# A change to a kernel

A Trainium2 kernel in raw Bass. Each change is traced through the code before it is run; then its result is given, and at the end why.

## The inputs

From the reference program:

~~~python
D_MODEL = 1024
BATCH = 1
SEQ = 128
DEPTH = 2
DEC_BATCH = 1
DEC_SEQ = 512
PAST_LEN = 256
GRID_W = 64
HEAD_DIM = 64
N_Q_HEADS = 8
N_KV_HEADS = 2
GQA_GROUP = N_Q_HEADS // N_KV_HEADS
ATTN_WIDTH = N_Q_HEADS * HEAD_DIM
KV_WIDTH = N_KV_HEADS * HEAD_DIM
CONV_WIDTH = D_MODEL // 2
CONV_K = 3
POOL_WIDTH = D_MODEL // 2
POOL_WINDOWS = (2, 4, 8, 16)
POOL_GROUP = POOL_WIDTH // len(POOL_WINDOWS)
MIX_WIDTH = CONV_WIDTH + ATTN_WIDTH
EVEN_IN = 3 * CONV_WIDTH + ATTN_WIDTH + 2 * KV_WIDTH
ODD_IN = ATTN_WIDTH + 2 * KV_WIDTH + POOL_WIDTH
EVEN_SPLITS = (CONV_WIDTH, 2 * CONV_WIDTH, 3 * CONV_WIDTH, 3 * CONV_WIDTH + ATTN_WIDTH, 3 * CONV_WIDTH + ATTN_WIDTH + KV_WIDTH)
ODD_SPLITS = (ATTN_WIDTH, ATTN_WIDTH + KV_WIDTH, ATTN_WIDTH + 2 * KV_WIDTH)
Q_BLOCK = 128
WINDOW = 128
D_FF = 2816
N_EXPERTS = 8
TOP_K = 2
D_FF_EXPERT = 1024
ROPE_THETA = 10000.0
EPS = 1e-6
N_EVEN = (DEPTH + 1) // 2
N_ODD = DEPTH // 2
kernel_name = 'hybrid_flow_prefix_trunk'
~~~

The reference program's inputs, by name, type and shape:

~~~text
x_prompt: float32 [1, 128, 1024]
x_sample: float32 [1, 512, 1024]
cache_k: float32 [1, 2, 2, 256, 64]
cache_v: float32 [1, 2, 2, 256, 64]
c: float32 [1, 1024]
c_ctx: float32 [1024]
norm1: float32 [2, 1024]
norm2: float32 [2, 1024]
w_mod: float32 [2, 1024, 6144]
b_mod: float32 [2, 6144]
ev_w_in: float32 [1, 1024, 2304]
ev_conv: float32 [1, 3, 512]
ev_q_norm: float32 [1, 64]
ev_k_norm: float32 [1, 64]
ev_w_out: float32 [1, 1024, 1024]
od_w_in: float32 [1, 1024, 1280]
od_q_norm: float32 [1, 64]
od_k_norm: float32 [1, 64]
od_sink: float32 [1, 8]
od_pool_w: float32 [1, 4, 128, 128]
od_pool_scale: float32 [1, 512]
od_w_out: float32 [1, 1024, 1024]
ffn_w1: float32 [1, 1024, 2816]
ffn_w3: float32 [1, 1024, 2816]
ffn_w2: float32 [1, 2816, 1024]
moe_router: float32 [1, 1024, 8]
moe_router_b: float32 [1, 8]
moe_w1: float32 [1, 8, 1024, 1024]
moe_w3: float32 [1, 8, 1024, 1024]
moe_w2: float32 [1, 8, 1024, 1024]
~~~

## The kernel

This version passes the check below. Parts that the changes do not touch are left out, as marked.

~~~python
from contextlib import ExitStack
import concourse.bass as bass
from concourse import mybir
F32 = mybir.dt.float32
F32R = mybir.dt.float32r
I32 = mybir.dt.int32
U32 = mybir.dt.uint32
ALU = mybir.AluOpType
ACT = mybir.ActivationFunctionType
AX = mybir.AxisListType.X
P = 128
D = 1024
KT = D // P
LAT, CTX = 512, 128
TOK = LAT + CTX
TT = TOK // P
HALF = TOK // 2
PAST = 256
HD = 64
# ... lines 20 to 43 left out
KEYS = PAST + TOK
KEY_TILES = KEYS // P
UNITS = 10
CTX_UNITS = 8
# ... lines 48 to 53 left out
T_ATT = (18, 144)
# ... lines 55 to 68 left out
O_ATT = (5, 20)
# ... lines 70 to 78 left out
    out, at = {}, 0
# ... lines 80 to 98 left out
def attn_tiles(layer, u):
# ... lines 100 to 102 left out
    for t in range((PAST + LAT) // P):
# ... lines 104 to 106 left out
        else:
            masks = {b + o: m for o, m in ((-1, 0), (1, 1)) if 0 <= b + o < 4}
            out.append((t, max(b - 1, 0), min(b + 2, 4), masks))
    return out
def build(nc, xT_d, kept_d, mixer_d, route_d, iota_d, slots0_d, cond_d, condT_d, wsh_d, wmod_d, ws_d, y_d, newk_d, newv_d, rows_d, slots_d, gates_d):
    with ExitStack() as ctx:
        def sb(name, shape, dt=F32, scope=ctx):
            return scope.enter_context(nc.sbuf_tensor(name, shape, dt))
        def sem(name):
            return ctx.enter_context(nc.semaphore(name))
# ... lines 117 to 130 left out
        def tA(c, n=TOK):
            return tmpA[:, c * PADW:c * PADW + n]
        def tB(c, n=TOK):
            return tmpB[:, c * PADW:c * PADW + n]
        with ExitStack() as r:
            mod_first = [sb("mod_first0", [P, 8, D], F32, r)]
            with ExitStack() as r2:
                mod_first.append(sb("mod_first1", [P, 8, D], F32, r2))
        with ExitStack() as r:
            h_hi = sb("h_hi", [P, KT, TOK], F32R, r)
            h_lo = sb("h_lo", [P, KT, TOK], F32R, r)
        with ExitStack() as r:
            h32 = sb("h32", [P, KT, TOK], F32, r)
        with ExitStack() as r:
            sb("h_again", [P, 2 * KT * TOK], F32, r)
            with ExitStack() as r2:
                mix_hi = sb("mix_hi", [P, KT, TOK], F32R, r2)
                mix_lo = sb("mix_lo", [P, KT, TOK], F32R, r2)
                q = sb("q", [P, 4, TOK], F32, r2)
# ... lines 150 to 155 stand in the diff
                z_rot = sb("z_rot", [P, 2, LAT], F32, r2)
                rstd_wide = sb("rstd_wide", [P, TOK], F32, r2)
                sb("gap1", [P, KT * TOK - 2 * LAT - TOK], F32, r2)
                dump = sb("dump", [P, D], F32, r2)
            with ExitStack() as r2:
                fh_hi = sb("fh_hi", [P, 8, TOK], F32R, r2)
                fh_lo = sb("fh_lo", [P, 8, TOK], F32R, r2)
            with ExitStack() as r2:
                tok = sb("tok", [P, TT, D], F32, r2)
                six = sb("six", [P, 6, D], F32, r2)
                with ExitStack() as r3:
                    e_hl = sb("e_hl", [P, 8, 2 * CAP], F32R, r3)
                route = sb("route", [P, NROUTE], F32, r2)
                rt = sb("rt", [P, 12, TT * NE], F32, r2)
                rc = sb("rc", [P, 6, 20], F32, r2)
                size = sb("size", [P, 5, NE], F32, r2)
# ... lines 172 to 181 left out
        with ExitStack() as r:
            keysA = [sb(f"keysA{i}", [P, KEYS], F32R, r) for i in range(2)]
            keysB = [sb(f"keysB{i}", [P, KEYS], F32R, r) for i in range(2)]
            vals = [sb(f"vals{i}", [P, KEY_TILES, P], F32, r) for i in range(2)]
            qA = [sb(f"qA{i}", [P, 512], F32R, r) for i in range(2)]
            qB = [sb(f"qB{i}", [P, 512], F32R, r) for i in range(2)]
            probs = [sb(f"probs{i}", [P, 512], F32, r) for i in range(3)]
            masks_r = sb("masks_r", [P, 2, P], F32R, r)
            ident_r = sb("ident_r", [P, P], F32R, r)
            spread = sb("spread", [P, 5 * P], F32, r)
            den_row = sb("den_row", [P, 2, P], F32, r)
# ... lines 193 to 205 left out
        rows, gate_rows, y = six[:, 0:2], six[:, 2:4], six[:, 4:6]
# ... lines 207 to 215 left out
        rowmax = sb("rowmax", [P, 2, 4])
# ... lines 217 to 231 left out
        pp = [ctx.enter_context(nc.psum_tensor(f"pp{i}", [P, 1024], F32)) for i in range(2)]
        pm = ctx.enter_context(nc.psum_tensor("pm", [P, 1024], F32))
        popr = ctx.enter_context(nc.psum_tensor("popr", [P, 1024], F32))
        po, prow = popr[:, 0:512], popr[:, 512:1024]
        kept_in, mixer_in, route_in, pool_moved = (sem(n) for n in ("kept_in", "mixer_in", "route_in", "pool_moved"))
        slab_in = [sem(f"slab_in{i}") for i in range(4)]
        mod_in = [sem(f"mod_in{i}") for i in range(2)]
        w_hi_done, w_lo_done = sem("w_hi_done"), sem("w_lo_done")
        mod_first_in = [sem(f"mod_first_in{i}") for i in range(4)]
        sh_in = [sem(f"sh_in{i}") for i in range(len(SHIFT_PARTS))]
        x_halves = [sem(f"x_half{i}") for i in range(2)]
        condT_in, root_turned, condT_ready, sh_done, sh_row, sh_turned = (sem(n) for n in ("condT_in", "root_turned", "condT_ready", "sh_done", "sh_row", "sh_turned"))
        cond_in, cond_ready, mod_used, mod_kept = (sem(n) for n in ("cond_in", "cond_ready", "mod_used", "mod_kept"))
        tile_done = sem("tile_done")
        tile_free = [sem(f"tile_free{i}") for i in range(2)]
        pm_done, pm_free, po_done, po_free = sem("pm_done"), sem("pm_free"), sem("po_done"), sem("po_free")
        sq_ready, sq_used, scaled, h_hi_done, h_ready = (sem(n) for n in ("sq_ready", "sq_used", "scaled", "h_hi_done", "h_ready"))
        prod_hi, prod_lo = sem("prod_hi"), sem("prod_lo")
        zsq_ready, sums_done, root_ready, rstd_ready, spread_done, rotated, k_hi_done = (sem(n) for n in (
            "zsq_ready", "sums_done", "root_ready", "rstd_ready", "spread_done", "rotated", "k_hi_done"))
        pooled, pool_hi, pads_zero = sem("pooled"), sem("pool_hi"), sem("pads_zero")
        pool_step, cached_ready, keys_ready, q_hi_done, q_lo_done, max_ready, max_turned, max_in, sink_in = (sem(n) for n in (
            "pool_step", "cached_ready", "keys_ready", "q_hi_done", "q_lo_done", "max_ready", "max_turned", "max_in", "sink_in"))
        scores_done, exp_done, values_done, inverse_done, out_ready, out_hi_done, out_kept = (sem(n) for n in (
# ... lines 256 to 262 stand in the diff
            sem(n) for n in ("onehot_ready", "from_found", "from_kept", "to_kept", "dve_step"))
        rows_in, rows_out, x_out, turned = (sem(n) for n in ("rows_in", "rows_out", "x_out", "turned"))
        slots_set, meta_ready, meta_out, slots_in = (sem(n) for n in ("slots_set", "meta_ready", "meta_out", "slots_in"))
        gates_out, gates_in, gates_ready = (sem(n) for n in ("gates_out", "gates_in", "gates_ready"))
        g_hi_done, out_done, y_kept, e_turned = (sem(n) for n in ("g_hi_done", "out_done", "y_kept", "e_turned"))
        copied, silu_done, gated = sem("copied"), sem("silu_done"), sem("gated")
        low_copied, low_added = sem("low_copied"), sem("low_added")
# ... lines 270 to 274 left out
        pieces = ((0, HALF, 0), (HALF, LAT, 0), (LAT, TOK, 1))
# ... lines 276 to 283 left out
        def taken(eng, t, it=0, step=0):
            eng.wait_ge(tile_free[t % 2], half(t, it, step) + 1)
# ... lines 286 to 320 left out
        def unit_rows(u):
            g = u % 2
            return slice(g * HD, g * HD + HD), slice((1 - g) * HD, (1 - g) * HD + HD)
        def unit_q(u, i):
            rows, _ = unit_rows(u)
            if u >= CTX_UNITS:
                return q[rows, :, LAT:TOK]
            return q[rows, bass.ds(i + u // 2, 1), 0:LAT].rearrange("p a (b n) -> p (a b) n", b=4)
        def unit_mix(buf, u, i):
            rows, _ = unit_rows(u)
            if u >= CTX_UNITS:
                return buf[rows, 0:4, LAT:TOK]
            return buf[rows, bass.ds(i + u // 2, 1), 0:LAT].rearrange("p a (b n) -> p (a b) n", b=4)
        def blocks(a):
# ... lines 335 to 346 stand in the diff
        def key_step(l, u, k=0):
            return STEPS * l + (6 * u + k if u <= CTX_UNITS else 6 * CTX_UNITS + u - CTX_UNITS + k)
        @block.sync
        def _(sp):
            sp.dma_start(kept[:], kept_d).then_inc(kept_in, 16)
            sp.dma_start(condT[:], condT_d).then_inc(condT_in, 16)
            def load_scale(b):
# ... lines 354 to 388 left out
            sp.wait_ge(tile_done, T_X)
# ... lines 390 to 416 left out
        def _(pool):
# ... lines 418 to 441 left out
            def attention(l):
                G = nc.gpsimd
                pool.wait_ge(tile_done, T_ATT[l])
                pool.wait_ge(mixer_in, 16)
                for g in range(2):
                    rows, others = unit_rows(g)
                    kc = mx("kc", l * PAST, PAST)[rows]
                    alone(G.tensor_copy(keysA[g][rows, 0:PAST], kc))
                    alone(G.tensor_tensor(keysA[g][others, 0:PAST], kc, keysA[g][rows, 0:PAST].bitcast(F32), ALU.subtract))
                    if g == 0:
                        if l == 1:
                            alone(G.tensor_copy(masks_r[:, 0], mx("mprev")))
                            alone(G.tensor_copy(masks_r[:, 1], mx("mnext")))
                        G.tensor_copy(ident_r[:], ident).then_inc(cached_ready, 1)
                    alone(G.tensor_copy(keysB[g][0:HD, 0:PAST], kc))
                    alone(G.memset(keysB[g][HD:HD + 1].bitcast(F32), -1.0))
                    alone(G.memset(vals[g][:, :, others], 1.0))
                    alone(G.tensor_copy(vals[g][:, 0:PAST // P, rows],
                                        mx("vc", l * PAST, PAST).rearrange("p (t n) -> p t n", n=P)[:, :, rows]))
                    alone(G.memset(den_row[HD:HD + 1, g, others], 1.0))
                    G.memset(den_row[HD:HD + 1, g, rows], 0.0).then_inc(out_kept, 1)
                    pool.wait_ge(out_kept, (UNITS + 2) * l + g + 1)
                pool.wait_ge(cached_ready, l + 1)
                def unit(u, nu, i):
                    n, out = UNITS * l + u + 1, blocks(att_out(u)[unit_rows(u)[0]])
                    pool.wait_ge(out_ready, i * 2 + n)
                    pool.wait_ge(out_kept, i * 2 + ((UNITS + 2) * l + u + 2))
                    G.tensor_copy(unit_mix(mix_hi, u, i), out).then_inc(out_hi_done, 1)
                    pool.wait_ge(out_hi_done, i * 2 + n)
                    G.tensor_tensor(unit_mix(mix_lo, u, i), out, unit_mix(mix_hi, u, i).bitcast(F32), ALU.subtract
                                    ).then_inc(out_kept, 1)
                units(pool, unit)
            load_mods(1, 9)
            attention(0)
            for n in range(4):
                load_mods(9 + n, 10 + n)
                squares(1, range(2 * n, min(2 * n + 2, KT - 1)))
            load_mods(13, (2 * NMOD - MOD_FIRST) // 2)
# ... lines 480 to 489 left out
            nc.gpsimd.tensor_tensor(modraw[1][:], modraw[1][:], modraw[0][:], ALU.subtract).then_inc(gates_ready, 1)
            attention(1)
            squares(3, range(KT - 1))
            pool.wait_ge(tile_done, T_OUT[1] + 8)
# ... lines 494 to 496 left out
            def take_turn():
                nc.gpsimd.tensor_tensor(turn[:], ident[:, 0:1], ident[:, 0:1], ALU.mult).then_inc(turned, 1)
# ... lines 499 to 502 left out
            def next_rows(j):
                pool.wait_ge(turned, j * 2 + 1)
                pool.wait_ge(tile_done, j * ITEM_TILES + T_W13)
# ... lines 506 to 544 left out
        def _(pe):
            mm = nc.tensor.matmul
            def tile_slot(t, it, step):
                if t >= 2 or step:
                    pe.wait_ge(tile_free[t % 2], half(t, it, step))
                return pp[t % 2]
# ... lines 551 to 663 left out
            def sums(l, n):
# ... lines 665 to 671 left out
                mm(po, mx("rot"), norm_row(n)[:, 0:LAT], start=True, stop=True).then_inc(po_done, 1)
            def spread_out(l, n):
                pe.wait_ge(rstd_ready, 5 * l + n + 1)
                pe.wait_ge(po_free, O_ROT[l] + n + 1)
# ... lines 676 to 679 left out
            def pool_product(g):
# ... lines 681 to 683 left out
                for a, b, x in pieces:
                    at = a + (8 if x == 0 else CTX0 - LAT)
                    last = mm(pm[:, at_bank(a, b)], mx("poolw", g * P, P), tB((g + 1) % 2, PADW)[:, at:at + b - a],
# ... lines 687 to 693 left out
                last.then_inc(pm_done, 1)
            def attention(l):
                pe.wait_ge(cached_ready, l + 1)
                pe.wait_ge(k_hi_done, 2 * l + 1)
                pe.wait_ge(keys_ready, 2 * l + 1)
                def max_scores(u, b, i):
                    if b == 0:
# ... lines 701 to 712 stand in the diff
                        pe.wait_ge(max_in, i * 2 + (UNITS * l + u))
                    for b in range(4):
                        last = mm(prow[0:1, b * P:(b + 1) * P], rowmax_r[:, u % 2, b:b + 1], ident_r[:], start=True, stop=True)
                    last.then_inc(max_turned, 1)
                def scores(u, k, i):
                    t, b0, b1, masks = attn_tiles(l, u)[k]
                    x = key_step(l, u, k)
                    at, keys = slice(b0 * P, b1 * P), slice(t * P, (t + 1) * P)
                    bank = pm[:, x % 2 * 512:x % 2 * 512 + 512]
                    if k >= 2:
# ... lines 723 to 732 stand in the diff
                def values(u, k, i):
# ... lines 734 to 760 stand in the diff
                    max_scores(0, b, 0)
                pe.wait_ge(rotated, 5 * l + 5)
                turn_max(0, 0)
                pe.wait_ge(pm_free, M_V[l] + 1)
                pe.wait_ge(key_rows_in, l + 1)
                pe.wait_ge(k_hi_done, 2 * l + 2)
# ... lines 767 to 772 stand in the diff
                else:
                    pe.wait_ge(pm_free, M_NORM[3])
                def attended(kt):
                    if kt == 0:
                        pe.wait_ge(out_kept, (UNITS + 2) * (l + 1))
                slab(S_OUT[l], T_OUT[l], mix_hi, mix_lo, ready=attended, order=(4, 5, 6, 7, 0, 1, 2, 3))
                for n in range(1, 4):
                    slab(S_OUT[l] + n, T_OUT[l] + 2 * n, mix_hi, mix_lo)
            def ffn():
                s, t, p = S_FFN, T_FFN, P_FFN
                for n, hidden in enumerate(FFN_PARTS):
                    if n == 0:
                        slab(s, t, h_hi, h_lo, ready=h_written(1))
                        slab(s + 1, t + 2, h_hi, h_lo)
                    with pe.Fori(int(n == 0), hidden // 2) as i:
# ... lines 788 to 795 left out
            def routing():
# ... lines 797 to 803 left out
                def token_major(t):
# ... lines 805 to 807 left out
                    last.then_inc(tile_done, 1)
# ... lines 809 to 824 left out
            def residual_rows():
                for t in range(TT):
# ... lines 827 to 829 left out
                    last.then_inc(tile_done, 1)
            def experts():
# ... lines 832 to 837 left out
                def gather(j, x, t):
# ... lines 839 to 844 left out
                    last.then_inc(tile_done, 1)
                def gather_small(j, x, t):
# ... lines 847 to 850 left out
                    last.then_inc(tile_done, 1)
                def small_item(j, last):
                    def hidden(i, w):
# ... lines 854 to 862 left out
                        ins.then_inc(tile_done, 2)
# ... lines 864 to 896 left out
                def large_item(j):
                    for c in range(8):
                        for m in range(2):
# ... lines 900 to 910 left out
                            for kt in range(KT):
                                a = (slice(None), kt, slice(m * P, m * P + P))
                                both = g_hl[:, kt].rearrange("p x n -> p (x n)")
# ... lines 914 to 922 left out
                    for n in range(4):
# ... lines 924 to 927 left out
                        for sl, (s0, m) in enumerate(SLOT_TILES):
                            if n >= 2:
                                pe.wait_ge(y_kept, j * 8 + (2 * n - 3 + sl))
                            for f in range(8):
# ... lines 932 to 937 left out
                                else:
                                    both = e_hl[:, f, s0:s0 + P]
# ... lines 940 to 967 left out
        def _(act):
# ... lines 969 to 1010 left out
            def copy_tile(t, dst):
                act.wait_ge(tile_done, t + 1)
                A(two(dst), banks(pp[t % 2]), ACT.Copy).then_inc(tile_free[t % 2], 1)
            def project_in(l):
                s, t = S_IN[l], T_IN[l]
                if l == 1:
                    act.wait_ge(pads_zero, 2)
                    for n in range(2):
                        if n:
                            hi(s + 1)
                        for c in range(2):
# ... lines 1022 to 1024 left out
                            act.wait_ge(tile_done, t + c + 1)
# ... lines 1026 to 1028 left out
                            ins.then_inc(tile_free[(t + c) % 2], 1)
                        s, t = s + 1, t + 2
                else:
                    for n in range(2):
# ... lines 1033 to 1037 left out
                        for c in range(2):
                            taken(act, t + 4 + c)
                            A(mix_hi[:, 4 + 2 * n + c], tB(c), ACT.Copy).then_inc(prod_hi, 1)
# ... lines 1041 to 1062 left out
            def keep_norm_tile(l, n):
                t = norm_tile(l, n)
                act.wait_ge(tile_done, t + 1)
                if n >= 2:
                    act.wait_ge(sums_done, 5 * l + n - 1)
                A(two(z_sq[:, n % 2]), banks(pp[t % 2]), ACT.Square, scale=HD ** -0.5).then_inc(zsq_ready, 1)
                A(two(norm_row(n)), banks(pp[t % 2]), ACT.Copy, scale=kp("gain", 2 * l + (n == 2), 1)).then_inc(tile_free[t % 2], 1)
            def square_root(l, n):
                act.wait_ge(sums_done, 5 * l + n + 1)
                A(root[:].rearrange("p t h -> p (t h)"), prow[:, 0:2 * TT], ACT.Sqrt, bias=eps[:]).then_inc(root_ready, 1)
            def pool_hi_part(g):
                act.wait_ge(pm_done, M_POOL + g + 1)
                A(two(mix_hi[:, 4 + g]), banks(pm), ACT.Copy, scale=kp("pscale", g, 1)).then_inc(pool_hi, 1)
            def qk_norm(l):
                act.wait_ge(tile_done, T_ATT[l])
                act.wait_ge(rotated, 5 * l + 3)
                def key_hi(g):
                    rows, _ = unit_rows(g)
                    A(keysA[g][rows, PAST:KEYS], k[rows], ACT.Copy).then_inc(k_hi_done, 1)
                key_hi(0)
                q_hi(l, 0, 0)
                key_hi(1)
                for g in range(2):
                    last = A(keysB[g][0:HD, PAST:KEYS], k[unit_rows(g)[0]], ACT.Copy)
                last.then_inc(key_rows_in, 1)
                act.wait_ge(pm_done, M_V[l] + 1)
                for g in range(2):
                    rows, _ = unit_rows(g)
                    last = A(vals[g][:, PAST // P:, rows], pm[:, 0:TOK].rearrange("p (t n) -> p t n", n=P)[:, :, rows], ACT.Copy)
                last.then_inc(pm_free, 1)
                act.dma_start(newk_d[l], k[:, LAT:TOK]).then_inc(kv_out, 16)
                taken(act, T_IN[l] + 2 * S_QKV[l] + 5)
# ... lines 1095 to 1106 stand in the diff
                        for b in range(parts):
                            at = slice(b * 512 // parts, (b + 1) * 512 // parts)
                            last = A(tA(u % 2, 512)[HD:HD + 1, at], row[:, at].bitcast(F32), ACT.Exp,
                                     bias=sinkcur[HD:HD + 1, u % 2, b:b + 1], scale=-SCALE)
                        last.then_inc(sink_in, 1)
                def exps(u, k, i):
                    _, b0, b1, _ = attn_tiles(l, u)[k]
                    x = key_step(l, u, k)
                    act.wait_ge(scores_done, i * 12 + (x + 1))
                    if x >= 3 and k >= 3:
                        act.wait_ge(values_done, i * 12 + (x - 2))
                    A(probs[x % 3][:, b0 * P:b1 * P], pm[:, x % 2 * 512 + b0 * P:x % 2 * 512 + b1 * P], ACT.Exp, scale=SCALE
                      ).then_inc(exp_done, 1)
                def unit(u, nu, i):
                    for k in range(len(attn_tiles(l, u))):
# ... lines 1122 to 1136 stand in the diff
                    if S_OUT[l] + n + 1 < S_MOE:
                        hi(S_OUT[l] + n + 1)
                    squares(2 * l + 1, 2 * n - 2, 2 * n - 1)
            def ffn():
                act.wait_ge(kv_out, 32)
                s, t, p = S_FFN, T_FFN, P_FFN
                for hidden in FFN_PARTS:
                    hi(s + 1)
                    with act.Fori(0, hidden // 2) as i:
                        for c in range(2):
                            act.wait_ge(tile_done, i * 4 + (t + c + 1))
                            A(two(tA(c)), banks(pp[(t + c) % 2]), ACT.Silu).then_inc(tile_free[(t + c) % 2], 1)
                        hi(s + 2, i, 2, 4)
                        for c in range(2):
                            taken(act, t + 2 + c, i, 4)
                            A(fh_hi[:, bass.ds(i * 2 + c, 1)], tB(c).unsqueeze(1), ACT.Copy).then_inc(prod_hi, 1)
# ... lines 1153 to 1159 left out
            def routing():
                act.wait_ge(pm_done, M_LOGIT + 1)
                A(two(tB(1))[0:NE], banks(pm)[0:NE], ACT.Copy).then_inc(pm_free, 1)
                for t in range(TT):
                    act.wait_ge(tile_done, T_TOK + t + 1)
                    A(tok[:, t], pp[(T_TOK + t) % 2][:, :], ACT.Copy).then_inc(tile_free[(T_TOK + t) % 2], 1)
# ... lines 1166 to 1168 left out
                for t in range(TT):
                    act.wait_ge(tile_done, T_X + t + 1)
                    A(x_rows[:, t], pp[(T_X + t) % 2][:, :], ACT.Copy).then_inc(tile_free[(T_X + t) % 2], 1)
            def hi_item(j, c):
# ... lines 1173 to 1175 left out
                A(w_hi[c0 % 3][:], raw[c0 % 4][:], ACT.Copy).then_inc(w_hi_done, 1)
            def experts():
                def turned(x, t, j):
                    act.wait_ge(tile_done, j * ITEM_TILES + (t + 1))
                    A(gathered_view(0, x), gather_banks(pp[t % 2]), ACT.Copy).then_inc(g_hi_done, 1)
                def small_item(j, last):
                    def hidden_hi(i):
                        act.wait_ge(e_turned, j * 4 + (i + 1))
                        A(e_hi[:, 2 * i:2 * i + 2, 0:SMALL], turned_bank(i).rearrange("p (m n) -> p m n", m=2), ACT.Copy).then_inc(prod_hi, 2)
                    for i in range(4):
                        t = T_W13 + 4 * i
                        if i:
                            act.wait_ge(tile_done, j * ITEM_TILES + t)
# ... lines 1189 to 1191 left out
                        act.wait_ge(tile_done, j * ITEM_TILES + (t + 2))
                        hi_item(j, 2 * i + 3)
                        A(tA(i % 2, SLAB), pp[0][:, 0:SLAB], ACT.Silu).then_inc(tile_free[0], 2)
                    hidden_hi(2)
                    for n in range(4):
                        if n < 2 or not last:
                            if n:
                                act.wait_ge(out_done, j * 8 + 2 * n)
                            else:
                                act.wait_ge(tile_done, j * ITEM_TILES + T_W13 + 16)
# ... lines 1202 to 1209 left out
                def large_item(j):
                    A(tok_root[:], zero[:], ACT.Silu)
                    for i in range(4):
                        t = T_W13 + 4 * i
                        if i:
                            act.wait_ge(tile_done, j * ITEM_TILES + t)
                            hi_item(j, 2 * i + 2)
                        for m in range(2):
                            if i:
                                act.wait_ge(gated, j * 8 + (2 * i + m - 1))
                            act.wait_ge(tile_done, j * ITEM_TILES + (t + m + 1))
                            A(tA(m, CAP), hidden_parts(0, m)[1], ACT.Copy).then_inc(copied, 1)
                        for m in range(2):
                            act.wait_ge(tile_free[m], half(t + m, j, ITEM_TILES) + 1)
                            A(tA(m, CAP), tA(m, CAP), ACT.Silu).then_inc(silu_done, 1)
                        if i:
                            for m in range(2):
                                A(e_hi[:, 2 * i - 2 + m], tB(m, CAP), ACT.Copy).then_inc(prod_hi, 1)
# ... lines 1228 to 1281 left out
        def _(dve):
# ... lines 1283 to 1356 left out
            def conv(n):
# ... lines 1358 to 1369 left out
                for c in range(2):
# ... lines 1371 to 1377 left out
                    dve.wait_ge(tile_done, t + 4 + c + 1)
                    V.tensor_tensor(two(tB(c)), banks(pp[(t + c) % 2]), two(y), ALU.mult).then_inc(tile_free[(t + c) % 2], 1)
                for c in range(2):
                    g = 2 * n + c
                    dve.wait_ge(prod_hi, g + 1)
                    V.tensor_tensor(mix_lo[:, 4 + g], tB(c), mix_hi[:, 4 + g].bitcast(F32), ALU.subtract).then_inc(prod_lo, 1)
            def pool_tile(g):
# ... lines 1385 to 1399 left out
                V.scalar_tensor_tensor(out[:, 8:CTX0 + CTX], src[:, 8:CTX0 + CTX], 1.0 / w, x[:, 8:CTX0 + CTX], ALU.mult,
                                       ALU.subtract).then_inc(pooled, 1)
            def pool_lo(g):
                dve.wait_ge(pool_hi, g + 1)
                V.scalar_tensor_tensor(two(mix_lo[:, 4 + g]), banks(pm), kp("pscale", g, 1), two(mix_hi[:, 4 + g].bitcast(F32)),
                                       ALU.mult, ALU.subtract).then_inc(pm_free, 1)
            def project_in(l):
# ... lines 1407 to 1423 left out
                V.memset(tA(0, PADW), 0.0).then_inc(pads_zero, 1)
                V.memset(tA(1, PADW), 0.0).then_inc(pads_zero, 1)
# ... lines 1426 to 1442 left out
            def rotate(l, n):
# ... lines 1444 to 1446 left out
                V.tensor_copy(rstd_wide[:].rearrange("p (x n) -> p x n", n=HD),
                              rstd[:].rearrange("p t h -> p (t h)").unsqueeze(2).to_broadcast([P, 2 * TT, HD])).then_inc(rstd_ready, 1)
                dve.wait_ge(po_done, 5 * l + n + 1)
                V.tensor_tensor(b, po, mx("sin"), ALU.mult).then_inc(po_free, 1)
# ... lines 1451 to 1453 left out
                V.tensor_tensor(z[:, 0:LAT], a, po, ALU.mult)
                V.tensor_tensor(z[:, LAT:TOK], z[:, LAT:TOK], prow[:, P:2 * P], ALU.mult).then_inc(rotated, 1)
            def key_lo(l, g):
                rows, others = unit_rows(g)
                dve.wait_ge(k_hi_done, 2 * l + g + 1)
                V.tensor_tensor(keysA[g][others, PAST:KEYS], k[rows], keysA[g][rows, PAST:KEYS].bitcast(F32), ALU.subtract
                                ).then_inc(keys_ready, 1)
            def qk_norm(l):
                t = T_ATT[l] - 1
                dve.wait_ge(tile_done, t + 1)
                V.tensor_copy(two(v[:]), banks(pp[t % 2])).then_inc(tile_free[t % 2], 1)
                key_lo(l, 0)
            def attention(l):
                dve.wait_ge(rotated, 5 * l + 5)
# ... lines 1468 to 1474 stand in the diff
                        t = T_ATT[l] + 4 * u + b
# ... lines 1476 to 1481 stand in the diff
                    if l == 0:
                        V.tensor_copy(rowmax_r[:, u % 2], rowmax[:, u % 2]).then_inc(max_ready, 1)
                        return
                    own, scaled_own = (a[:, head(u, i)] for a in (kp("sink"), sink8))
                    if u < CTX_UNITS:
                        own, scaled_own = own.to_broadcast([P, 4]), scaled_own.to_broadcast([P, 4])
                    V.tensor_copy(sinkcur[:, u % 2], own)
                    V.tensor_tensor(rowmax_r[:, u % 2], rowmax[:, u % 2], scaled_own, ALU.max).then_inc(max_ready, 1)
                def out(u, i):
                    rows, others = unit_rows(u)
                    dve.wait_ge(po_free, i * 2 + (O_ATT[l] + u + 1))
                    V.reciprocal(spread[rows, 0:512], att_out(u)[others]).then_inc(inverse_done, 1)
                    dve.wait_ge(inverse_done, i * 2 + (UNITS * l + u + 1))
                    V.tensor_tensor(att_out(u)[rows], att_out(u)[rows], spread[rows, 0:512], ALU.mult).then_inc(out_ready, 1)
                def prepare(u, i):
                    q_lo(u, i)
                    maxima(u, i)
                    keep_maxima(u, i)
                prepare(0, 0)
                key_lo(l, 1)
                for u in (1, 2):
                    prepare(u, 0)
                with dve.Fori(0, 2) as i:
# ... lines 1505 to 1514 stand in the diff
                    last = V.scalar_tensor_tensor(xT[:, d, a:b], pp[t % 2][:, at_bank(a, b)], modv[:, gate + d, x:x + 1], xT[:, d, a:b],
                                                  ALU.mult, ALU.add)
                last.then_inc(tile_free[t % 2], 1)
            def project_out(l):
                dve.wait_ge(po_free, O_ATT[l] + UNITS)
                for n in range(4):
# ... lines 1521 to 1527 left out
            def ffn():
                s, t, p, m = S_FFN, T_FFN, P_FFN, 40
                for part, hidden in enumerate(FFN_PARTS):
                    spare = 1 if part == 0 else 2
                    with dve.Fori(0, hidden // 2) as i:
# ... lines 1533 to 1536 left out
                        for c in range(2):
                            taken(dve, t + c, i, 4)
                            dve.wait_ge(tile_done, i * 4 + (t + 2 + c + 1))
                            V.tensor_tensor(two(tB(c)), banks(pp[(t + c) % 2]), two(tA(c)), ALU.mult).then_inc(tile_free[(t + c) % 2], 1)
                        for c in range(2):
                            dve.wait_ge(prod_hi, i * 2 + (p + c + 1))
                            at = (slice(None), bass.ds(i * 2 + c, 1))
                            V.tensor_tensor(fh_lo[at], tB(c).unsqueeze(1), fh_hi[at].bitcast(F32), ALU.subtract).then_inc(prod_lo, 1)
# ... lines 1545 to 1554 left out
            def lo_item(j, c):
                c0 = c % ITEM_SLABS
                dve.wait_ge(w_hi_done, slabs_done(j, c))
                V.tensor_tensor(w_lo[c0 % 3][:], raw[c0 % 4][:], w_hi[c0 % 3][:].bitcast(F32), ALU.subtract).then_inc(w_lo_done, 1)
            def routing():
                def row(i):
# ... lines 1561 to 1589 left out
                V.tensor_tensor(col(4), col(1), col(0), ALU.subtract).then_inc(gap_ready, 1)
                V.tensor_tensor(row(11), row(2), row(3), ALU.add).then_inc(mask_ready, 1)
# ... lines 1592 to 1787 left out
def shape_constants():
# ... lines 1789 to 1800 left out
    rows = np.repeat(np.arange(LAT // 64, dtype=f), 64)
# ... lines 1802 to 1833 left out
def lay_out(x):
# ... lines 1835 to 1856 left out
    at = 0
# ... lines 1858 to 1878 left out
    def rows(a):
# ... lines 1880 to 1916 left out
~~~

## The check

Each version is built for the chip and then run in the instruction-level simulator with its race detector on. The run must end, and the outputs must be finite and agree with the reference within bounds. A version can fail by a data race, a semaphore race, a deadlock, NaN or inf, wrong values, a read of memory that it has not written, or a refusal by the build. The simulator fills memory that was never written with NaN and refuses most reads of bytes that still belong to an earlier tile.

## Change 1, to the kernel above

~~~diff
--- before.py
+++ after.py
@@ -150,6 +150,11 @@
                 k = sb("k", [P, TOK], F32, r2)
                 v = sb("v", [P, TOK], F32, r2)
             with ExitStack() as r2:
+                sb("under_k", [P, 2 * KT * TOK + 4 * TOK], F32, r2)
+                q_over_k = sb("q_over_k", [P, LAT], F32R, r2)
+                sb("k_rest", [P, CTX], F32, r2)
+                q_over_v = sb("q_over_v", [P, LAT], F32R, r2)
+            with ExitStack() as r2:
                 z_sq = sb("z_sq", [P, 2, TOK], F32, r2)
                 dump_in = sb("dump_in", [P, D], F32, r2)
                 sb("gap0", [P, KT * TOK - 2 * TOK - D], F32, r2)
@@ -256,7 +261,7 @@
             "scores_done", "exp_done", "values_done", "inverse_done", "out_ready", "out_hi_done", "out_kept"))
         kv_out = sem("kv_out")
         gap_ready, gap_exp, mask_ready, routed = (sem(n) for n in ("gap_ready", "gap_exp", "mask_ready", "routed"))
-        key_rows_in = sem("key_rows_in")
+        key_rows_in, dens_in = sem("key_rows_in"), sem("dens_in")
         eps_set = sem("eps_set")
         tok_rstd_wide, tok_rstd_out = sem("tok_rstd_wide"), sem("tok_rstd_out")
         onehot_ready, from_found, from_kept, to_kept, dve_step = (
@@ -335,12 +340,18 @@
             return a.rearrange("p (b n) -> p b n", b=4)
         def att_out(u):
             return tB(u % 2, 512)
+        def q_top(u):
+            return q_over_k[:] if u == UNITS - 1 else qA[u % 2][:]
+        def q_low(u):
+            return q_over_v[:] if u == UNITS - 1 else qB[u % 2][:]
+        def values_bank(u):
+            return prow if u == UNITS - 1 else po
         def units(eng, unit):
             with eng.Fori(0, 3) as i:
                 unit(0, 1, i)
                 unit(1, 2, i)
-            for u in range(6, UNITS):
-                unit(u, u + 1 if u + 1 < UNITS else None, 0)
+            unit(6, 7, 0)
+            unit(7, None, 0)
         def head(u, i):
             g = u % 2
             return slice(4 * g, 4 * g + 4) if u >= CTX_UNITS else bass.ds(i + (4 * g + u // 2), 1)
@@ -701,12 +712,20 @@
                         pe.wait_ge(q_hi_done, i * 4 + 2 * (UNITS * l + u + 1))
                     out, at = tile_slot(T_ATT[l] + 4 * u + b, i, 8), 0
                     for k0, n, mask in attn_blocks(l, u)[b]:
-                        last = mm(out[:, at:at + n], qA[u % 2][:, b * P:(b + 1) * P], keysA[u % 2][:, k0:k0 + n],
+                        last = mm(out[:, at:at + n], q_top(u)[:, b * P:(b + 1) * P], keysA[u % 2][:, k0:k0 + n],
                                   start=True, stop=mask is None)
                         if mask is not None:
                             last = mm(out[:, at:at + n], ident_r[:], masks_r[:, mask], start=False, stop=True)
                         at += n
                     last.then_inc(tile_done, 1)
+                def max_context(u):
+                    pe.wait_ge(q_hi_done, 2 * (UNITS * l + u + 1))
+                    t = T_ATT[l] + 4 * u + (u - CTX_UNITS)
+                    out = tile_slot(t, 0, 0)
+                    for b in range(4):
+                        last = mm(out[:, b * P:(b + 1) * P], q_top(u)[:, b * P:(b + 1) * P], keysA[u % 2][:, PAST + LAT:KEYS],
+                                  start=True, stop=True)
+                    last.then_inc(tile_done, 4)
                 def turn_max(u, i):
                     pe.wait_ge(max_ready, i * 2 + (UNITS * l + u + 1))
                     if l or u:
@@ -723,10 +742,10 @@
                         pe.wait_ge(exp_done, i * 12 + (x - 1))
                     if k == 0:
                         pe.wait_ge(q_lo_done, i * 2 + (UNITS * l + u + 1))
-                    mm(bank[:, at], keysA[u % 2][:, keys], qA[u % 2][:, at], start=True, stop=False)
+                    mm(bank[:, at], keysA[u % 2][:, keys], q_top(u)[:, at], start=True, stop=False)
                     if k == 0:
                         pe.wait_ge(max_in, i * 2 + (UNITS * l + u + 1))
-                    last = mm(bank[:, at], keysB[u % 2][0:HD + 1, keys], qB[u % 2][0:HD + 1, at], start=False, stop=not masks)
+                    last = mm(bank[:, at], keysB[u % 2][0:HD + 1, keys], q_low(u)[0:HD + 1, at], start=False, stop=not masks)
                     for n, (b, m) in enumerate(masks.items()):
                         last = mm(bank[:, b * P:(b + 1) * P], ident_r[:], masks_r[:, m], start=False, stop=n == len(masks) - 1)
                     last.then_inc(scores_done, 1)
@@ -734,27 +753,40 @@
                     tiles = attn_tiles(l, u)
                     t, b0, b1, _ = tiles[k]
                     x = key_step(l, u, k)
+                    out = values_bank(u)
                     if k == 0:
-                        pe.wait_ge(po_free, i * 2 + (O_ATT[l] + u))
+                        if u < UNITS - 1:
+                            pe.wait_ge(po_free, i * 2 + (O_ATT[l] + u))
                         if l == 1:
                             pe.wait_ge(sink_in, i * 2 + (u + 1))
-                            mm(po, den_row[HD:HD + 1, u % 2], tA(u % 2, 512)[HD:HD + 1], start=True, stop=False)
+                            mm(out, den_row[HD:HD + 1, u % 2], tA(u % 2, 512)[HD:HD + 1], start=True, stop=False)
                     pe.wait_ge(exp_done, i * 12 + (x + 1))
                     at = slice(b0 * P, b1 * P)
-                    mm(po[:, at], vals[u % 2][:, t], probs[x % 3][:, at], start=k == 0 and l == 0, stop=k == len(tiles) - 1
+                    mm(out[:, at], vals[u % 2][:, t], probs[x % 3][:, at], start=k == 0 and l == 0, stop=k == len(tiles) - 1
                        ).then_inc(values_done, 1)
                 def unit(u, nu, i):
                     n = len(attn_tiles(l, u))
-                    for k in range(max(n, 5)):
-                        if k < n:
-                            scores(u, k, i)
-                            if k:
-                                values(u, k - 1, i)
+                    for k in range(n):
+                        scores(u, k, i)
+                        if k:
+                            values(u, k - 1, i)
                         if nu is not None and 1 <= k <= 4:
                             max_scores(nu, k - 1, i)
+                        if nu is None and k == 1:
+                            max_context(CTX_UNITS)
+                        if nu is None and k == 4:
+                            max_context(CTX_UNITS + 1)
+                            turn_max(CTX_UNITS, 0)
                     if nu is not None:
                         turn_max(nu, i)
                     values(u, n - 1, i)
+                    if nu is None:
+                        turn_max(CTX_UNITS + 1, 0)
+                def context():
+                    for u in (CTX_UNITS, CTX_UNITS + 1):
+                        scores(u, 0, 0)
+                    for u in (CTX_UNITS, CTX_UNITS + 1):
+                        values(u, 0, 0)
                 for b in range(4):
                     if b == 2:
                         turn_values(l)
@@ -767,6 +799,7 @@
                 pe.wait_ge(keys_ready, 2 * l + 2)
                 pe.wait_ge(out_kept, (UNITS + 2) * l + 2)
                 units(pe, unit)
+                context()
             def project_out(l):
                 if l == 0:
                     pe.wait_ge(prod_lo, P_FFN)
@@ -1095,12 +1128,16 @@
                 act.dma_start(newv_d[l], v[:, LAT:TOK]).then_inc(kv_out, 16)
             def q_hi(l, u, i):
                 for half_rows in (slice(0, HD), slice(HD, P)):
-                    A(blocks(qA[u % 2][half_rows]), unit_q(u, i), ACT.Copy).then_inc(q_hi_done, 1)
+                    A(blocks(q_top(u)[half_rows]), unit_q(u, i), ACT.Copy).then_inc(q_hi_done, 1)
             def attention(l):
                 def max_row(u, i):
                     act.wait_ge(max_turned, i * 2 + (UNITS * l + u + 1))
-                    row = qB[u % 2][HD:HD + 1]
+                    row = q_low(u)[HD:HD + 1]
                     A(row, prow[0:1, :], ACT.Copy).then_inc(max_in, 1)
+                    if l == 1 and u != CTX_UNITS:
+                        sink_row(u, i)
+                def sink_row(u, i):
+                    row = q_low(u)[HD:HD + 1]
                     if l == 1:
                         act.wait_ge(max_in, i * 2 + (UNITS * l + u + 1))
                         parts = 4 if u >= CTX_UNITS else 1
@@ -1122,15 +1159,36 @@
                         exps(u, k, i)
                         if nu is not None and k == 0:
                             q_hi(l, nu, i)
+                        if nu is None and k in (0, 2):
+                            q_hi(l, CTX_UNITS + k // 2, 0)
+                        if nu is None and k == 4:
+                            max_row(CTX_UNITS, 0)
                     if nu is not None:
                         max_row(nu, i)
+                    else:
+                        sink_row(CTX_UNITS, 0)
+                        max_row(CTX_UNITS + 1, 0)
                     last = key_step(l, u, len(attn_tiles(l, u)) - 1)
                     act.wait_ge(values_done, i * 12 + (last + 1))
                     act.wait_ge(out_kept, i * 2 + ((UNITS + 2) * l + u + 1))
                     A(att_out(u), po, ACT.Copy).then_inc(po_free, 1)
+                def context():
+                    for u in (CTX_UNITS, CTX_UNITS + 1):
+                        exps(u, 0, 0)
+                    act.wait_ge(out_kept, (UNITS + 2) * l + CTX_UNITS + 1)
+                    for u in (CTX_UNITS, CTX_UNITS + 1):
+                        rows, others = unit_rows(u)
+                        act.wait_ge(values_done, key_step(l, u) + 1)
+                        A(probs[2][rows], values_bank(u)[others], ACT.Copy).then_inc(dens_in, 1)
+                    for u in (CTX_UNITS, CTX_UNITS + 1):
+                        rows, others = unit_rows(u)
+                        A(att_out(CTX_UNITS)[rows], values_bank(u)[rows], ACT.Copy).then_inc(po_free, 1)
+                    act.wait_ge(out_ready, UNITS * (l + 1))
+                    A(mix_hi[:, 0:4, LAT:TOK], blocks(att_out(CTX_UNITS)), ACT.Copy).then_inc(out_hi_done, 2)
                 max_row(0, 0)
                 act.wait_ge(rotated, 5 * l + 5)
                 units(act, unit)
+                context()
             def project_out(l):
                 hi(S_OUT[l] + 1)
                 for n in range(1, 4):
@@ -1468,7 +1526,7 @@
                 def q_lo(u, i):
                     rows, _ = unit_rows(u)
                     dve.wait_ge(q_hi_done, i * 4 + 2 * (UNITS * l + u + 1))
-                    V.tensor_tensor(blocks(qB[u % 2][0:HD]), unit_q(u, i), blocks(qA[u % 2][rows]).bitcast(F32), ALU.subtract
+                    V.tensor_tensor(blocks(q_low(u)[0:HD]), unit_q(u, i), blocks(q_top(u)[rows]).bitcast(F32), ALU.subtract
                                     ).then_inc(q_lo_done, 1)
                 def maxima(u, i):
                     for b in range(4):
@@ -1476,6 +1534,11 @@
                         n = sum(x[1] for x in attn_blocks(l, u)[b])
                         dve.wait_ge(tile_done, i * 8 + (t + 1))
                         V.tensor_reduce(rowmax[:, u % 2, b:b + 1], pp[t % 2][:, 0:n], AX, ALU.max).then_inc(tile_free[t % 2], 1)
+                def maxima_context(u):
+                    out = pp[(u - CTX_UNITS) % 2][:, 0:512].rearrange("p (b n) -> p b n", b=4)
+                    dve.wait_ge(tile_done, T_ATT[l] + 4 * u + 4)
+                    for x in range(2):
+                        V.tensor_reduce(rowmax[:, u % 2, 2 * x:2 * x + 2], out[:, 2 * x:2 * x + 2], AX, ALU.max).then_inc(tile_free[x], 2)
                 def keep_maxima(u, i):
                     for b in (2, 3):
                         taken(dve, T_ATT[l] + 4 * u + b, i, 8)
@@ -1505,10 +1568,25 @@
                     for u in range(2):
                         out(u, i)
                         prepare(u + 3, i)
-                for u in range(4, UNITS):
-                    out(u, 0)
-                    if u + 3 < UNITS:
-                        prepare(u + 3, 0)
+                out(4, 0)
+                prepare(7, 0)
+                out(5, 0)
+                out(6, 0)
+                for u in (CTX_UNITS, CTX_UNITS + 1):
+                    maxima_context(u)
+                    keep_maxima(u, 0)
+                    q_lo(u, 0)
+                out(7, 0)
+                n = UNITS * (l + 1)
+                dve.wait_ge(dens_in, 2 * l + 2)
+                V.reciprocal(spread[:, 0:512], probs[2][:]).then_inc(inverse_done, 2)
+                dve.wait_ge(inverse_done, n)
+                dve.wait_ge(po_free, O_ATT[l] + UNITS)
+                both = att_out(CTX_UNITS)
+                V.tensor_tensor(both, both, spread[:, 0:512], ALU.mult).then_inc(out_ready, 2)
+                dve.wait_ge(out_hi_done, n)
+                V.tensor_tensor(mix_lo[:, 0:4, LAT:TOK], blocks(both), mix_hi[:, 0:4, LAT:TOK].bitcast(F32), ALU.subtract
+                                ).then_inc(out_kept, 2)
             def add_tile(t, d, gate, it=0, tstep=0, dyn=None):
                 dve.wait_ge(tile_done, it * tstep + (t + 1))
                 for a, b, x in pieces:
~~~

### Trace

1. The hunks, in order.
 - SBUF: `under_k`, `q_over_k`, `k_rest`, `q_over_v` are laid over `k` and `v`.
 - New semaphore `dens_in`.
 - Helpers `q_top`, `q_low`, `values_bank`. Unit 9 takes its queries from the overlays and its values bank from `prow`. `units` now stops at unit 7.
 - PE: `max_context` for units 8 and 9 (`pp`, `tile_done` +4), a bank choice in `values`, and `context()`.
 - ACT: early `q_hi` and `max_row`, `sink_row` split out, and `context()` touching `probs[2]`, `dens_in`, `po_free`, `out_hi_done` +2.
 - DVE: `maxima_context`, a new tail order, and a joint finish with `inverse_done`, `out_ready` and `out_kept`, each +2.

2. Do the overlays land on `k` and `v`? `under_k` is 2·KT·TOK + 4·TOK, the size of `mix_hi`, `mix_lo` and `q`. So `q_over_k` (512) covers `k[:, 0:512]`, `k_rest` covers the last 128, and `q_over_v` starts at `v`. The output DMAs read `k[:, LAT:TOK]` and `v[:, LAT:TOK]`, which do not overlap. `q_hi` for unit 9 follows `exps(7, 2)`. That needs PE scores, and PE waited `keys_ready, 2 * l + 2` before `units`, so DVE's reads of `k` are over. ACT waited `pm_done, M_V[l] + 1`, after PE's use of `v`. The overlays are clean.

3. Slots of the context maxima. T_ATT[0] = 18.
 - Unit 8: t = 18+32 = 50, slot 0, `tile_done` goes 50 to 54, and DVE waits 18+32+4 = 54.
 - Unit 9: t = 18+36+1 = 55, slot 1. Taking `half` as t//2 (its line is left out), PE needs 27 in `tile_free[1]`. Units 0 to 7 leave 25 and unit 8's second reduce adds 2.
 - So PE reaches the second tile only after both reads of unit 8. Each slot ends 4 higher, as with eight tiles.
 - `keep_maxima` asks T/2+18 and T/2+20, which these increments supply.
 - The first reduce frees slot 0 while the second still reads it, but the next writer of slot 0 comes after PE's wait on slot 1.

4. Can unit 7 deadlock?
 - PE at k=1 waits for `q_hi(8)`, which ACT issues after `exps(7,0)`. At k=4 it waits for `q_hi(9)` (after `exps(7,2)`) and for DVE's first context maximum.
 - DVE got there through `out(6)`, needing ACT's copy at the end of unit 6. `out(7)` stands after the maxima, so it blocks nothing.
 - `turn_max(8)` needs `max_in` 10l+8, from `max_row(7)`. ACT's `max_row(8)` after `exps(7,4)` needs only that turn.
 - `turn_max(9)` needs `max_in` 10l+9, then feeds `max_row(9)`. ACT has already issued `exps(7,5)`, so `values(7,5)` can finish. No cycle appears.

5. Banks and buffers in `context()`.
 - Steps are x=48 and 49, in `pm` halves 0 and 1. The old readers were steps 46 and 47, whose `exp_done` counts 47 and 48 PE waited for in unit 7's values.
 - `probs[0]` and `probs[1]` were last read by values 45 and 46. ACT waited `values_done` 48 at the end of unit 7, which also frees `probs[2]`.
 - `prow` is overwritten by `values(9)` after `scores(9)` waited `max_in`, so ACT has read the turned row. `po` waits for unit 7's copy through `po_free`.
 - Unit 8's sink row goes to `tA(0)` and unit 9's to `tA(1)`. Their readers for units 6 and 7 came earlier on PE.

6. The denominators. ACT copies `po[64:128]` to `probs[2][0:64]` and `prow[0:64]` to `probs[2][64:128]`, each after its `values_done`. ACT may read PSUM. DVE waits `dens_in` 2l+2 before the reciprocal, then `inverse_done` n and `po_free` O_ATT+10 before the product. `tB(0)` is rewritten only after `out_kept` 12l+9, meaning 2 initial plus units 0 to 6, so unit 6's readers are done. Data and legality hold.

7. Now `out_hi_done`, which had one incrementing engine, Pool. Pool's unit 7 does `G.tensor_copy(unit_mix(mix_hi, u, i), out).then_inc(out_hi_done, 1)`, then `pool.wait_ge(out_hi_done, i * 2 + n)` with n = 10l+8, then reads that `mix_hi`. ACT adds `A(mix_hi[:, 0:4, LAT:TOK], ...).then_inc(out_hi_done, 2)`. Does anything order ACT's increment after Pool's wait?
 - ACT's waits before it in `context()` are `scores_done`, then `out_kept` 12l+9, which covers Pool units 0 to 6, then `values_done`, then `out_ready` 10(l+1).
 - `out_ready` comes from DVE, whose chain after `out(7)` is `dens_in`, its own `inverse_done`, and `po_free` from ACT. No link goes through Pool's unit 7.
 - With units 0 to 6 finished the count is 10l+7. If ACT adds 2 first, the count is 10l+9 and Pool's wait for 10l+8 passes without its own copy complete.
 - Pool's subtract would then read `mix_hi` that this wait was meant to protect. The Trainium skill's GPSIMD page says Pool instructions in sequence are no barrier between the cores, and completion counts only for what waits on the semaphore. Here each core stays on its own partitions, but the wait itself is ambiguous.

8. Is this likely in time? After `out(7)` raises `out_ready` to 10l+8, Pool has one 64-partition copy of 512 elements, while DVE needs a reciprocal and a product and ACT a copy. Pool would usually be first, so values would come out right. A detector of ordering does not rely on that speed.

9. The other shared counts. `out_kept` takes DVE's +2 after `out_hi_done` 10(l+1), which cannot be reached without Pool's unit 7 copy. Pool's last wait on it (12l+9) stands before that copy in Pool's order. The +2 may cross Pool's last +1, but PE asks for 12(l+1), which needs all of them. `out_ready` and `inverse_done` are raised by DVE alone here, and `dens_in` by ACT alone.

10. Weighing: layout, slots, banks and progress hold in the printed lines. The one fault is Pool's wait on `out_hi_done` in unit 7, which ACT's unordered +2 can meet as well as Pool's own +1, in both layers. The forecast is a semaphore race, with doubt only over whether the detector flags an order that timing favours.

Verdict before the run: it fails with a semaphore race (chance of passing: 27 in 100).

### Result

The version failed with a data race.

~~~text
RaceCondition: Single-core race (core 0)
WRITE(spread) without proper synchronization with prior op READ(spread) which is DVE instruction #242, but this WRITE is only synchronized with DVE instructions through #241.
Prior Instruction I-8948 : DVE TensorTensor wait:S[inverse_done]>=8 out=[dt.float32@tmpB_set+86688:[[1344, 64], [1, 512]]] in=[dt.float32@tmpB_set+86688:[[1344, 64], [1, 512]], dt.float32@spread_set+40960:[[640, 64], [1, 512]]] op=AluOpType.mult  update:S[out_ready]++1
Current Instruction I-8950 : DVE Reciprocal out=[dt.float32@spread_set:[[640, 128], [1, 512]]] in=[dt.float32@probs2_set:[[512, 128], [1, 512]]]  update:S[inverse_done]+=2
~~~

## Trying a fix

The prior `TensorTensor`, which waits `inverse_done`>=8 and raises `out_ready`, is the product of `out(7)` in layer 0: it reads `spread` from partition 64. The current `Reciprocal`, which adds 2 to `inverse_done`, is the joint one over all 128 partitions. Its wait on `dens_in` follows ACT's copies; their `out_kept` wait reaches only Pool's unit 6, so nothing covers instruction #242. Single units alternate halves of `spread`; the change's `V.reciprocal(spread[:, 0:512], probs[2][:])` takes both halves at once. DVE must first wait for `out_ready` at `n - 2`, the count of units 0 to 7. The same kind of slip is step 7's: ACT's +2 on `out_hi_done` can precede Pool's unit 7 increment. ACT needs a wait for that count too.

~~~diff
--- before.py
+++ after.py
@@ -1185,4 +1185,5 @@
                         A(att_out(CTX_UNITS)[rows], values_bank(u)[rows], ACT.Copy).then_inc(po_free, 1)
                     act.wait_ge(out_ready, UNITS * (l + 1))
+                    act.wait_ge(out_hi_done, UNITS * (l + 1) - 2)
                     A(mix_hi[:, 0:4, LAT:TOK], blocks(att_out(CTX_UNITS)), ACT.Copy).then_inc(out_hi_done, 2)
                 max_row(0, 0)
@@ -1580,4 +1581,5 @@
                 n = UNITS * (l + 1)
                 dve.wait_ge(dens_in, 2 * l + 2)
+                dve.wait_ge(out_ready, n - 2)
                 V.reciprocal(spread[:, 0:512], probs[2][:]).then_inc(inverse_done, 2)
                 dve.wait_ge(inverse_done, n)
~~~

`out_ready` at 10l+8 includes the product of `out(7)`, so the joint write follows its read. `out_hi_done` at 10l+8 includes Pool's unit 7 copy, so ACT's +2 comes after every increment that Pool's wait counts. Neither wait can block: both counts come from units 0 to 7, which need nothing from the joint finish. The remaining risk is a fault in the context tail or a left-out line that this first race hid; the printed counts show none. Chance of passing: 82 in 100.

The patched version passed the check.

The run confirms that the patched version passes, not on a chip. The `out_ready` wait cures the fault on `spread`. The `out_hi_done` wait closes a race that no run showed, and no run tested it alone. ACT's context copy must now follow Pool's unit 7 copy. The joint finish stays.

## Why change 1 failed

The deciding rule is the one the message applies: a DVE write needs a wait or an explicit drain proving that the earlier DVE read completed, and queue order does not count.

Before the change the two halves of `spread` alternated by unit. The reader two units earlier was covered by `po_free`: ACT raised it after an `out_kept` wait that Pool met only after `out_ready`.

On a chip, the Trainium skill's VectorE page gives a model in which an instruction is held until earlier ones finish when its start quadrants differ. The multiply starts in quadrant 2 for input and output, the reciprocal in quadrant 0, so it is held. By that model only the checker objects; not run.

The trace in hindsight. Step 6 went wrong. It says the reciprocal waits `dens_in` and closes with "Data and legality hold". It checked `probs[2]`, the banks and `tB(0)`, but never asked who had last read `spread`. The printed code showed it: `out(u)` touches only `spread[rows, 0:512]`, while the new reciprocal takes both halves.

Step 10's "The one fault" is therefore false. Step 7's race on `out_hi_done` follows from the printed lines, but the run stopped at `spread` and never showed it. An increment that a wait does not count is safe when it is ordered after the wait or after the increments that the wait counted. In the patched version ACT's +2 meets the second condition.

To carry over. When per-half operations on a scratch buffer are merged into one that writes both halves, list the last reader of each half and name a completion wait that covers it, even when reader and writer share the VectorE queue.
